# A change to a kernel

A Trainium2 kernel in Tile. Each change is traced through the code before it is run; then its result is given, and at the end why.

## The reference

~~~python
import numpy as np
def setup_inputs():
    batch, seq, hidden, n_heads = (16, 512, 768, 12)
    head_dim = hidden // n_heads
    return {'x': np.random.randn(batch, seq, hidden).astype(np.float32), 'weight': np.random.randn(hidden, hidden).astype(np.float32), 'cos': np.random.randn(seq, head_dim).astype(np.float32), 'sin': np.random.randn(seq, head_dim).astype(np.float32), 'n_heads': n_heads}
def reference(x: np.ndarray, weight: np.ndarray, cos: np.ndarray, sin: np.ndarray, n_heads: int) -> np.ndarray:
    batch, seq, hidden = x.shape
    head_dim = hidden // n_heads
    y = np.matmul(x, weight)
    y = y.reshape(batch, seq, n_heads, head_dim)
    y1, y2 = (y[..., :head_dim // 2].copy(), y[..., head_dim // 2:].copy())
    cos_exp = cos[np.newaxis, :, np.newaxis, :].copy()
    sin_exp = sin[np.newaxis, :, np.newaxis, :].copy()
    cos1, cos2 = (cos_exp[..., :head_dim // 2].copy(), cos_exp[..., head_dim // 2:].copy())
    sin1, sin2 = (sin_exp[..., :head_dim // 2].copy(), sin_exp[..., head_dim // 2:].copy())
    out1 = y1 * cos1 - y2 * sin1
    out2 = y2 * cos2 + y1 * sin2
    out = np.concatenate([out1, out2], axis=-1)
    return out.reshape(batch, seq, hidden).astype(np.float32)
import numpy as _np_drawn
_drawn = setup_inputs
def setup_inputs():
    _np_drawn.random.seed(54217700)
    return _drawn()
~~~

## The kernel

This version passes the check below.

~~~python
from contextlib import ExitStack
import numpy as np
import concourse.bass as bass
import concourse.tile as tile
from concourse import mybir
from concourse.bass import ds, ts
from concourse._compat import with_exitstack
FP32 = mybir.dt.float32
FP16 = mybir.dt.float16
MULT = mybir.AluOpType.mult
ADD = mybir.AluOpType.add
@with_exitstack
def kernel_body(
    ctx: ExitStack,
    tc: tile.TileContext,
    x: bass.AP,
    weight: bass.AP,
    cos: bass.AP,
    sin: bass.AP,
    n_heads: int,
    out: bass.AP,
):
    nc = tc.nc
    P = nc.NUM_PARTITIONS
    B, S, H = x.shape
    NH = int(n_heads)
    D = H // NH
    HD = D // 2
    NKT = H // P
    NMB = B * S // P
    SB = S // P
    NSPLIT = [(0, 512), (512, H - 512)]
    HALVES = [(0, H // 2), (H // 2, H // 2)]
    FIRST = 3
    AHEAD = 8
    xf = x.rearrange("b s h -> (b s) h")
    of = out.rearrange("b s h -> (b s) h")
    konst = ctx.enter_context(tc.tile_pool(name="konst", bufs=1))
    ident = konst.tile([P, P], FP16)
    cos_sb = konst.tile([P, SB, D], FP32)
    tee_sb = konst.tile([P, SB, D], FP32)
    w_raw = konst.tile([P, NKT, H], FP32)
    w_sb = konst.tile([P, NKT, H], FP16)
    xpool = ctx.enter_context(tc.tile_pool(name="xpool", bufs=AHEAD + 3))
    cpool = ctx.enter_context(tc.tile_pool(name="cpool", bufs=4))
    tpool = ctx.enter_context(tc.tile_pool(name="tpool", bufs=FIRST + 2))
    rpool = ctx.enter_context(tc.tile_pool(name="rpool", bufs=4))
    opool = ctx.enter_context(tc.tile_pool(name="opool", bufs=5))
    pt_pool = ctx.enter_context(tc.tile_pool(name="pt", bufs=2, space=bass.MemoryType.PSUM))
    py_pool = ctx.enter_context(tc.tile_pool(name="py", bufs=3, space=bass.MemoryType.PSUM))
    xss, x16, xTT, psys, ovs = {}, {}, {}, {}, {}
    def copy(eng, o, i_):
        if eng is nc.scalar:
            eng.copy(out=o, in_=i_)
        else:
            eng.tensor_copy(out=o, in_=i_)
    def load(i):
        xss[i] = xpool.tile([P, H], FP32, tag="xs", name="xs")
        nc.sync.dma_start(out=xss[i], in_=xf[ts(i, P), :])
    wv = weight.rearrange("(kt p) n -> p kt n", p=P)
    def load_w(kt):
        nc.sync.dma_start(out=w_raw[:, kt], in_=wv[:, kt])
    def cast_w(kt):
        nc.vector.tensor_copy(out=w_sb[:, kt], in_=w_raw[:, kt])
    def cast(i, eng):
        x16[i] = cpool.tile([P, H], FP16, tag="xc", name="xc")
        copy(eng, x16[i], xss.pop(i))
    def transpose(i, eng):
        xc = x16.pop(i)
        pt = pt_pool.tile([P, NKT, P], FP16, tag="pt", name="pt")
        for kt in range(NKT):
            nc.tensor.transpose(pt[:, kt, :], xc[:, ts(kt, P)], ident)
        xTT[i] = tpool.tile([P, NKT, P], FP16, tag="xT", name="xT")
        copy(eng, xTT[i], pt)
    def mm(i, kt, parts=NSPLIT):
        if i not in psys:
            psys[i] = py_pool.tile([P, 2, 512], FP32, tag="psy", name="psy").rearrange(
                "p b n -> p (b n)"
            )
        for noff, nsz in parts:
            nc.tensor.matmul(
                psys[i][:, ds(noff, nsz)],
                xTT[i][:, kt, :],
                w_sb[:, kt, ds(noff % H, nsz)],
                start=(kt == 0),
                stop=(kt == NKT - 1),
            )
    def rope(i, c0, n, ps, add_eng):
        sb = i % SB
        nh = n // D
        tv = rpool.tile([P, H], FP32, tag="tv", name="tv")[:, :n]
        qv = rpool.tile([P, H], FP32, tag="qv", name="qv")[:, :n]
        nc.vector.tensor_tensor(
            out=tv.rearrange("p (h d) -> p h d", d=D),
            in0=ps.rearrange("p (h d) -> p h d", d=D),
            in1=cos_sb[:, sb, :].unsqueeze(1).broadcast_to((P, nh, D)),
            op=MULT,
        )
        nc.vector.tensor_tensor(
            out=qv.rearrange("p (h t d) -> p h t d", t=2, d=HD),
            in0=ps.rearrange("p (h t d) -> p h t d", t=2, d=HD)[:, :, ::-1, :],
            in1=tee_sb[:, sb, :].rearrange("p (t d) -> p t d", t=2)
            .unsqueeze(1).broadcast_to((P, nh, 2, HD)),
            op=MULT,
        )
        ov = ovs[i]
        add_eng.tensor_tensor(out=ov[:, ds(c0, n)], in0=tv, in1=qv, op=ADD)
    def rope_whole(i):
        ovs[i] = opool.tile([P, H], FP32, tag="ov", name="ov")
        rope(i, 0, H, psys.pop(i)[:, 0:H], nc.gpsimd)
    def store(i):
        nc.scalar.dma_start(out=of[ts(i, P), :], in_=ovs.pop(i))
    id_dram = nc.inline_tensor(np.eye(P, dtype=np.float16), name="identity")
    nc.scalar.dma_start(out=ident, in_=id_dram.ap())
    load(0)
    load_w(0)
    load_w(1)
    load(1)
    load_w(2)
    nc.scalar.dma_start(out=cos_sb, in_=cos.rearrange("(sb p) d -> p sb d", p=P))
    nc.scalar.dma_start(out=tee_sb, in_=sin.rearrange("(sb p) d -> p sb d", p=P))
    load_w(3)
    load(2)
    load_w(4)
    load_w(5)
    for i in range(FIRST, AHEAD):
        load(i)
    cast(0, nc.vector)
    transpose(0, nc.vector)
    for kt in (0, 1):
        cast_w(kt)
        mm(0, kt)
    cast(1, nc.scalar)
    transpose(1, nc.scalar)
    mm(1, 0)
    mm(1, 1)
    for kt in (2, 3):
        cast_w(kt)
        mm(0, kt)
        mm(1, kt)
    cast(2, nc.scalar)
    transpose(2, nc.scalar)
    nc.vector.tensor_scalar_mul(
        out=tee_sb[:, :, 0:HD], in0=tee_sb[:, :, 0:HD], scalar1=-1.0
    )
    for kt in range(4):
        mm(2, kt)
    for kt in (4, 5):
        cast_w(kt)
        if kt == 5:
            cast(3, nc.scalar)
            transpose(3, nc.scalar)
        for i in range(FIRST):
            mm(i, kt)
            if kt == 5:
                rope_whole(i)
                xTT.pop(i)
    cast(4, nc.scalar)
    for i in range(FIRST, NMB):
        if i + AHEAD - FIRST < NMB:
            load(i + AHEAD - FIRST)
        if i + 2 < NMB:
            cast(i + 2, nc.scalar) if i + 2 > 4 else None
        if i + 1 < NMB:
            transpose(i + 1, nc.scalar)
        if i < NMB - 1:
            for kt in range(NKT):
                mm(i, kt)
            rope_whole(i)
            store(i - 3)
    i = NMB - 1
    ovs[i] = opool.tile([P, H], FP32, tag="ov", name="ov")
    for n, (c0, sz) in enumerate(HALVES):
        for kt in range(NKT):
            if i not in psys:
                psys[i] = py_pool.tile([P, 2, 512], FP32, tag="psy", name="psy")
            nc.tensor.matmul(
                psys[i][:, n, 0:sz],
                xTT[i][:, kt, :],
                w_sb[:, kt, ds(c0, sz)],
                start=(kt == 0),
                stop=(kt == NKT - 1),
            )
    for j in range(NMB - 4, NMB - 1):
        store(j)
    for n, (c0, sz) in enumerate(HALVES):
        rope(i, c0, sz, psys[i][:, n, 0:sz], nc.vector)
        nc.sync.dma_start(out=of[ts(i, P), ds(c0, sz)], in_=ovs[i][:, ds(c0, sz)])
_INS = ['x', 'weight', 'cos', 'sin', 'n_heads']
_OUTS = [((16, 512, 768), 'float32')]
_NUMBERS = {'n_heads': 12}
def kernel(**inputs):
    import numpy as _np
    import concourse.bacc as _bacc
    import concourse.tile as _tile
    from concourse import mybir as _mybir
    from concourse.bass_utils import run_bass_kernel_spmd as _run
    nc = _bacc.Bacc("TRN2", target_bir_lowering=False, num_devices=1)
    arrays, args = {}, []
    for name in _INS:
        if name in _NUMBERS:
            args.append(_NUMBERS[name])
            continue
        a = _np.ascontiguousarray(inputs[name])
        if a.dtype.kind in "iu":
            a = a.astype(_np.int64)
        arrays[f"in_{name}_dram"] = a
        args.append(nc.dram_tensor(f"in_{name}_dram", a.shape, _mybir.dt.from_np(a.dtype), kind="ExternalInput").ap())
    for i, (shape, dtype) in enumerate(_OUTS):
        dt = _mybir.dt.from_np(_np.dtype(dtype))
        args.append(nc.dram_tensor(f"out_{i}_dram", shape, dt, kind="ExternalOutput").ap())
    with _tile.TileContext(nc) as tc:
        kernel_body(tc, *args)
    r = _run(nc, [arrays], core_ids=[0])
    got = tuple(r.results[0][f"out_{i}_dram"] for i in range(len(_OUTS)))
    return got[0]
~~~

## The check

Each version is built for the chip and then run in the instruction-level simulator with its race detector on. The run must end, and the outputs must be finite and agree with the reference within bounds. A version can fail by a data race, a semaphore race, a deadlock, NaN or inf, wrong values, a read of memory that it has not written, or a refusal by the build. The simulator fills memory that was never written with NaN and refuses most reads of bytes that still belong to an earlier tile. Tile gives a tile its slot at its first write; tiles of one tag take their slots in the order in which the code first writes them, while other ready work may be reordered; a deadlock over slots is found when the kernel is built.

## Change 1, to the kernel above

~~~diff
--- before.py
+++ after.py
@@ -26,65 +26,74 @@
     NH = int(n_heads)
     D = H // NH
     HD = D // 2
-    NKT = H // P
+    R = 32
+    NQ = P // R
+    KQ = H // NQ
+    NT = KQ // (2 * R)
     NMB = B * S // P
     SB = S // P
     NSPLIT = [(0, 512), (512, H - 512)]
     HALVES = [(0, H // 2), (H // 2, H // 2)]
-    FIRST = 3
-    AHEAD = 8
-    xf = x.rearrange("b s h -> (b s) h")
     of = out.rearrange("b s h -> (b s) h")
     konst = ctx.enter_context(tc.tile_pool(name="konst", bufs=1))
-    ident = konst.tile([P, P], FP16)
     cos_sb = konst.tile([P, SB, D], FP32)
     tee_sb = konst.tile([P, SB, D], FP32)
-    w_raw = konst.tile([P, NKT, H], FP32)
-    w_sb = konst.tile([P, NKT, H], FP16)
-    xpool = ctx.enter_context(tc.tile_pool(name="xpool", bufs=AHEAD + 3))
-    cpool = ctx.enter_context(tc.tile_pool(name="cpool", bufs=4))
-    tpool = ctx.enter_context(tc.tile_pool(name="tpool", bufs=FIRST + 2))
+    w_raw = konst.tile([P, NT, 2, H], FP32)
+    w_sb = konst.tile([P, NT, 2, H], FP16)
+    xpool = ctx.enter_context(tc.tile_pool(name="xpool", bufs=3))
+    cpool = ctx.enter_context(tc.tile_pool(name="cpool", bufs=2))
+    tpool = ctx.enter_context(tc.tile_pool(name="tpool", bufs=2))
     rpool = ctx.enter_context(tc.tile_pool(name="rpool", bufs=4))
     opool = ctx.enter_context(tc.tile_pool(name="opool", bufs=5))
-    pt_pool = ctx.enter_context(tc.tile_pool(name="pt", bufs=2, space=bass.MemoryType.PSUM))
-    py_pool = ctx.enter_context(tc.tile_pool(name="py", bufs=3, space=bass.MemoryType.PSUM))
+    py_pool = ctx.enter_context(tc.tile_pool(name="py", bufs=4, space=bass.MemoryType.PSUM))
+    NJ = S // R
     xss, x16, xTT, psys, ovs = {}, {}, {}, {}, {}
-    def copy(eng, o, i_):
-        if eng is nc.scalar:
-            eng.copy(out=o, in_=i_)
-        else:
-            eng.tensor_copy(out=o, in_=i_)
-    def load(i):
-        xss[i] = xpool.tile([P, H], FP32, tag="xs", name="xs")
-        nc.sync.dma_start(out=xss[i], in_=xf[ts(i, P), :])
-    wv = weight.rearrange("(kt p) n -> p kt n", p=P)
-    def load_w(kt):
-        nc.sync.dma_start(out=w_raw[:, kt], in_=wv[:, kt])
-    def cast_w(kt):
-        nc.vector.tensor_copy(out=w_sb[:, kt], in_=w_raw[:, kt])
-    def cast(i, eng):
-        x16[i] = cpool.tile([P, H], FP16, tag="xc", name="xc")
-        copy(eng, x16[i], xss.pop(i))
-    def transpose(i, eng):
-        xc = x16.pop(i)
-        pt = pt_pool.tile([P, NKT, P], FP16, tag="pt", name="pt")
-        for kt in range(NKT):
-            nc.tensor.transpose(pt[:, kt, :], xc[:, ts(kt, P)], ident)
-        xTT[i] = tpool.tile([P, NKT, P], FP16, tag="xT", name="xT")
-        copy(eng, xTT[i], pt)
-    def mm(i, kt, parts=NSPLIT):
+    def load(b, j0=0, nj=NJ):
+        if b not in xss:
+            xss[b] = xpool.tile([P, NJ, KQ], FP32, tag="xs", name="xs")
+        for q in range(NQ):
+            nc.sync.dma_start(
+                out=xss[b][ts(q, R), j0 : j0 + nj, :],
+                in_=x[b, ds(j0 * R, nj * R), ts(q, KQ)].rearrange("(j r) k -> r j k", r=R),
+            )
+    def load_w(t):
+        for q in range(NQ):
+            nc.scalar.dma_start(
+                out=w_raw[ts(q, R), t],
+                in_=weight[ds(q * KQ + t * 2 * R, 2 * R), :].rearrange(
+                    "(r e) n -> r e n", e=2
+                ),
+            )
+    def prepare(b, g0=0, ng=SB, eng=None):
+        if b not in x16:
+            x16[b] = cpool.tile([P, SB, NT, NQ, 2 * R], FP16, tag="xc", name="xc")
+            xTT[b] = tpool.tile([P, SB, NT, NQ, 2 * R], FP16, tag="xT", name="xT")
+        for g in range(g0, g0 + ng):
+            src = xss[b][:, ts(g, NQ), :].rearrange("p j (t r) -> p t j r", t=NT)
+            if eng is nc.vector:
+                nc.vector.tensor_copy(out=x16[b][:, g], in_=src)
+            else:
+                nc.scalar.copy(out=x16[b][:, g], in_=src)
+        nc.vector.transpose(
+            out=xTT[b][:, ds(g0, ng)].bitcast(FP32).rearrange("p g t j r -> p (g t j r)"),
+            in_=x16[b][:, ds(g0, ng)].bitcast(FP32).rearrange("p g t j r -> p (g t j r)"),
+        )
+    def mm(i, t, parts=NSPLIT):
+        b, g = divmod(i, SB)
         if i not in psys:
             psys[i] = py_pool.tile([P, 2, 512], FP32, tag="psy", name="psy").rearrange(
                 "p b n -> p (b n)"
             )
-        for noff, nsz in parts:
-            nc.tensor.matmul(
-                psys[i][:, ds(noff, nsz)],
-                xTT[i][:, kt, :],
-                w_sb[:, kt, ds(noff % H, nsz)],
-                start=(kt == 0),
-                stop=(kt == NKT - 1),
-            )
+        xT = xTT[b].rearrange("p g t j (r e) -> p g t j r e", e=2)
+        for e in range(2):
+            for noff, nsz in parts:
+                nc.tensor.matmul(
+                    psys[i][:, ds(noff, nsz)],
+                    xT[:, g, t, :, :, e].rearrange("p j r -> p (j r)"),
+                    w_sb[:, t, e, ds(noff, nsz)],
+                    start=(t == 0 and e == 0),
+                    stop=(t == NT - 1 and e == 1),
+                )
     def rope(i, c0, n, ps, add_eng):
         sb = i % SB
         nh = n // D
@@ -110,81 +119,57 @@
         rope(i, 0, H, psys.pop(i)[:, 0:H], nc.gpsimd)
     def store(i):
         nc.scalar.dma_start(out=of[ts(i, P), :], in_=ovs.pop(i))
-    id_dram = nc.inline_tensor(np.eye(P, dtype=np.float16), name="identity")
-    nc.scalar.dma_start(out=ident, in_=id_dram.ap())
-    load(0)
-    load_w(0)
-    load_w(1)
-    load(1)
-    load_w(2)
+    for g in range(SB):
+        load(0, g * NQ, NQ)
+        if g < NT:
+            load_w(g)
     nc.scalar.dma_start(out=cos_sb, in_=cos.rearrange("(sb p) d -> p sb d", p=P))
     nc.scalar.dma_start(out=tee_sb, in_=sin.rearrange("(sb p) d -> p sb d", p=P))
-    load_w(3)
+    load(1)
     load(2)
-    load_w(4)
-    load_w(5)
-    for i in range(FIRST, AHEAD):
-        load(i)
-    cast(0, nc.vector)
-    transpose(0, nc.vector)
-    for kt in (0, 1):
-        cast_w(kt)
-        mm(0, kt)
-    cast(1, nc.scalar)
-    transpose(1, nc.scalar)
-    mm(1, 0)
-    mm(1, 1)
-    for kt in (2, 3):
-        cast_w(kt)
-        mm(0, kt)
-        mm(1, kt)
-    cast(2, nc.scalar)
-    transpose(2, nc.scalar)
+    for g in range(NT):
+        prepare(0, g, 1, nc.scalar)
+        for e in range(2):
+            nc.vector.tensor_copy(out=w_sb[:, g, e], in_=w_raw[:, g, e])
+        for t in range(g):
+            mm(g, t)
+        for i in range(g + 1):
+            mm(i, g)
     nc.vector.tensor_scalar_mul(
         out=tee_sb[:, :, 0:HD], in0=tee_sb[:, :, 0:HD], scalar1=-1.0
     )
-    for kt in range(4):
-        mm(2, kt)
-    for kt in (4, 5):
-        cast_w(kt)
-        if kt == 5:
-            cast(3, nc.scalar)
-            transpose(3, nc.scalar)
-        for i in range(FIRST):
-            mm(i, kt)
-            if kt == 5:
-                rope_whole(i)
-                xTT.pop(i)
-    cast(4, nc.scalar)
-    for i in range(FIRST, NMB):
-        if i + AHEAD - FIRST < NMB:
-            load(i + AHEAD - FIRST)
-        if i + 2 < NMB:
-            cast(i + 2, nc.scalar) if i + 2 > 4 else None
-        if i + 1 < NMB:
-            transpose(i + 1, nc.scalar)
-        if i < NMB - 1:
-            for kt in range(NKT):
-                mm(i, kt)
-            rope_whole(i)
-            store(i - 3)
+    prepare(0, NT, 1, nc.scalar)
+    for i in range(NT):
+        rope_whole(i)
+    for i in range(NT, NMB - 1):
+        b, g = divmod(i, SB)
+        if g == 0 and b + 2 < B:
+            load(b + 2)
+        if b + 1 < B:
+            prepare(b + 1, g, 1)
+        for t in range(NT):
+            mm(i, t)
+        rope_whole(i)
+        store(i - 3)
     i = NMB - 1
     ovs[i] = opool.tile([P, H], FP32, tag="ov", name="ov")
+    ps = py_pool.tile([P, 2, 512], FP32, tag="psy", name="psy")
+    b, g = divmod(i, SB)
+    xT = xTT[b].rearrange("p g t j (r e) -> p g t j r e", e=2)
     for n, (c0, sz) in enumerate(HALVES):
-        for kt in range(NKT):
-            if i not in psys:
-                psys[i] = py_pool.tile([P, 2, 512], FP32, tag="psy", name="psy")
-            nc.tensor.matmul(
-                psys[i][:, n, 0:sz],
-                xTT[i][:, kt, :],
-                w_sb[:, kt, ds(c0, sz)],
-                start=(kt == 0),
-                stop=(kt == NKT - 1),
-            )
+        for t in range(NT):
+            for e in range(2):
+                nc.tensor.matmul(
+                    ps[:, n, 0:sz],
+                    xT[:, g, t, :, :, e].rearrange("p j r -> p (j r)"),
+                    w_sb[:, t, e, ds(c0, sz)],
+                    start=(t == 0 and e == 0),
+                    stop=(t == NT - 1 and e == 1),
+                )
     for j in range(NMB - 4, NMB - 1):
         store(j)
     for n, (c0, sz) in enumerate(HALVES):
-        rope(i, c0, sz, psys[i][:, n, 0:sz], nc.vector)
+        rope(i, c0, sz, ps[:, n, 0:sz], nc.vector)
         nc.sync.dma_start(out=of[ts(i, P), ds(c0, sz)], in_=ovs[i][:, ds(c0, sz)])
 _INS = ['x', 'weight', 'cos', 'sin', 'n_heads']
 _OUTS = [((16, 512, 768), 'float32')]
~~~

### Trace

1. Hunks in the diff's order.
 - Constants: `R=32`, `NQ=4`, `KQ=192`, `NT=3` replace `NKT=6`; `FIRST`, `AHEAD`, `xf` and `ident` go.
 - Pools: `xpool` 3, `cpool` 2, `tpool` 2, `py` 4; `pt` goes; the weights become `[P, NT, 2, H]`.
 - `load`, `load_w`: four DMAs each, one per 32-partition quadrant.
 - `prepare`: a scalar (or vector) cast and a vector transpose on an FP32 bitcast, per 128-token group.
 - `mm`: contraction over `t` and `e`, with a stride-2 stationary operand.
 - Startup, main loop and last block are rewritten.

2. Space. Per partition: `xs` 16*192*4 = 12288 B, three slots 36864. `xc` and `xT` are 4*3*4*64*2 = 6144 B each, two slots each, 24576. `w_raw` 18432, `w_sb` 9216, tables 2048, `rpool` 24576, `opool` 15360. The sum is about 131 kB, far under 208 KiB. In PSUM, four `psy` tiles of two banks fill the eight banks exactly, and `pt` no longer needs any.

3. Does the load layout agree with the weights? `xss[b][q*32+r, j, k]` receives `x[b, j*32+r, q*192+k]`. The cast places column `k = t*64+c` at `x16[b][p, g, t, j, c]`. Seen as FP32, each word is a pair (2c, 2c+1). A 32×32 block transpose, which the Trainium skill gives as VectorE's form of transpose, puts at partition `q*32+c` the words for tokens r = 0..31. So `xT[q*32+c, g, t, j, (r e)]` is x at token `(4g+j)*32+r`, feature `q*192+t*64+2c+e`. `load_w` reads `weight[ds(q * KQ + t * 2 * R, 2 * R), :]` as `(r e)`, giving row `q*192+t*64+2r+e` on partition `q*32+r`. The features agree, and 4*32*3*2 = 768 covers H.

4. Is the stationary operand legal? `xT[:, g, t, :, :, e]` has j step 64 and r step 2 with count 32; since 2*32 = 64, `(j r)` merges into one step-2 run of 128. Output row j*32+r matches the token within block g. fp16 pairs from normal data have exponents well below all ones, so the FP32 view holds no NaN pattern.

5. Accumulation flags at startup. g=0: mm(0,0). g=1: mm(1,0), mm(0,1), mm(1,1). g=2: mm(2,0), mm(2,1), mm(0,2), mm(1,2), mm(2,2). Each block sees t = 0, 1, 2 in order, starting at t=0,e=0 and stopping at t=2,e=1. The 512 and 256 column parts lie in different banks, so neither start clears the other's bits. Three tiles are open, with four slots.

6. Who writes the transposed groups? For batch 0: `for g in range(NT): prepare(0, g, 1, nc.scalar)` writes groups 0, 1, 2, and `prepare(0, NT, 1, nc.scalar)` writes group 3. All four are written before mm(0..3).

7. First trips of the main loop, `for i in range(NT, NMB - 1)`:
 - i=3: `divmod(3, 4)` = (0, 3). `prepare(b + 1, g, 1)` is prepare(1, 3, 1), which creates `x16[1]` and `xTT[1]` and writes only group 3. mm(3, t) reads batch 0 group 3, which is written.
 - i=4: (1, 0). load(3); prepare(2, 0, 1) writes batch 2 group 0. mm(4, t) reads `xTT[1]` group 0.
 Was prepare(1, 0, 1) ever called? It would need i=0 in this loop, which starts at 3. The startup loop calls `prepare` with batch 0 only, and `for i in range(NT): rope_whole(i)` calls no `prepare`. So groups 0, 1 and 2 of `xTT[1]` have no writer.

8. Could an earlier write cover those bytes? `tpool` has two slots; `xTT[0]` takes one and `xTT[1]` the other at its first write, the transpose of group 3. That transpose covers `ds(3, 1)` only, 1536 of 6144 bytes. Nothing used the second slot before, so groups 0..2 there are memory never written. Blocks 4, 5 and 6 read them as the stationary operand; block 7 reads group 3, which is good.

9. Middle and end. i=4..7 prepare batch 2 groups 0..3, all before block 8, so batch 2 is whole, and so on up to batch 15, prepared at i=56..59. Only batch 1 is short. i=62 is the last trip; the tail handles i=63, batch 15 group 3, with two 384-column halves in separate banks. `store(j)` for 60..62 completes what `store(i - 3)` reached (59).

10. Can slots deadlock before i=4? `xTT[2]` needs the slot of `xTT[0]`, whose last reader mm(3) comes earlier in the code. load(3) needs the slot of `xss[0]`, whose last reader is prepare(0, 3). Both are free to proceed.

11. Rank. The missing prepare of batch 1 groups 0..2 is certain on every schedule. mm(4, 0) is the first matmul in program order to consume unwritten SBUF. If the read itself were let through, the NaN fill would reach block 4's PSUM and the output, so E is the same fault seen later. No earlier refusal by the build follows from these lines. The forecast is failure by a read of never-written memory.

Verdict before the run: it reads memory that it has not written, or goes out of bounds (chance of passing: 3 in 100).

### Result

The version read memory that it had not written, or went out of bounds.

~~~text
RuntimeError: Attempt to read data for sbuf tensor xT_196 (id: 25) accessed memory that's uninitialized
~~~

## Trying a fix

Steps 7 and 8 found this fault. The uninitialized SBUF tensor `xT_196` carries the name given to the `xTT` tiles, so it is likely `xTT[1]`, first consumed at `mm(4, 0)`. A repair must supply the preparation of batch 1 groups 0 to 2 before the main loop.

~~~diff
--- before.py
+++ after.py
@@ -141,4 +141,5 @@
     prepare(0, NT, 1, nc.scalar)
     for i in range(NT):
+        prepare(1, i, 1)
         rope_whole(i)
     for i in range(NT, NMB - 1):
~~~

The three added calls write groups 0, 1 and 2 of batch 1, and trip i=3 writes group 3, so every later block reads a whole batch. `load(1)` precedes them. `cpool` and `tpool` have two slots each, and batch 1 takes the second one, so no slot count grows. Batch 2 still waits only for batch 0. The remaining risk is a fault in the layout or in the FP32-view transpose that the first failure hid. Chance of passing: 88 in 100.

The patched version passed the check.

The pass confirms that the three calls of `prepare(1, i, 1)` cure the fault, and it shows no second one in layout, transpose or slots; the patched version was not run on a chip. The repair did not have to stand before the main loop, as was said before the run: each group of batch 1 need only be prepared before its own block's matmuls, group 0 before `mm(4, 0)`. The three calls add no ordering beyond what the missing writes need, and all of the change stays. What it gives up is spreading: batch 1 groups 0 to 2 are prepared before the main loop, not one per trip.

## Why change 1 failed

The rule comes from the message: the bytes that a matmul reads must be written before it reads them. The kernel before the change kept it block by block: startup transposed blocks 0 to 3, and each trip from i=3 called `transpose(i + 1, nc.scalar)`, so no block was skipped. By the code, a chip would be harmed too (not run): 384 output rows would come from leftover SBUF bytes instead of x.

The trace in hindsight. The forecast of the trace was right. Step 7 decided it by running i=3 and i=4 by hand and listing the callers of `prepare`; step 8 ruled out an earlier write to the slot. Step 6 is false as written: "All four are written before mm(0..3)". `prepare(0, 1, 1, nc.scalar)` follows mm(0, 0), and the call for group 2 follows mm(0, 1); the true fact is that each group is prepared before its own block's matmuls, which suffices. The recounted space sum, 131072 bytes, and 1536 of 6144 bytes stand. The patched version keeps the layout, pairing and accumulation of steps 3 to 5, so its pass bears them out in the simulator.

To carry over. When a loop prepares the next batch one group per trip and its first index is moved past a batch's start, list which groups of the next batch the shortened first batch still produces and match each against its first reader.
